# A change to a kernel

A Trainium2 kernel in Tile. Each change is traced through the code before it is run; then its result is given, and at the end why.

## The inputs

From the reference program:

~~~python
D_MODEL = 1024
BATCH = 1
SEQ = 1024
DEPTH = 1
M_HEADS = 4
M_HEAD_DIM = D_MODEL // M_HEADS
M_WIDTH = M_HEADS * M_HEAD_DIM
M_CONV = 4
M_CHUNK = 128
R_HEAD_DIM = 64
R_WIDTH = D_MODEL
R_HEADS = R_WIDTH // R_HEAD_DIM
R_DECAY_RANK = 64
R_AAA_RANK = 64
R_GATE_RANK = 128
R_GN_EPS = 64e-5
D_FF = 128 * ((8 * D_MODEL // 3 + 127) // 128)
LN_EPS = 1e-5
ALPHA = (2 * DEPTH) ** 0.25
BETA = (8 * DEPTH) ** -0.25
R_COLS = 3 * R_WIDTH + R_DECAY_RANK + R_AAA_RANK + R_GATE_RANK
W_IN_SPLITS = (M_WIDTH, M_WIDTH, M_WIDTH, M_WIDTH, M_HEADS, M_HEADS, R_COLS, D_MODEL, D_MODEL)
W_IN_COLS = 4 * M_WIDTH + 2 * M_HEADS + R_COLS + 2 * D_MODEL
R_SPLITS = (R_WIDTH, R_WIDTH, R_WIDTH, R_DECAY_RANK, R_AAA_RANK, R_GATE_RANK)
kernel_name = 'hybrid_mlstm_rwkv7_macaron_deepnorm'
_first_inputs = setup_inputs
_narrow_inputs = setup_inputs
~~~

The reference program's inputs, by name, type and shape:

~~~text
x: float32 [1, 1024, 1024]
ffn1_w_gate: float32 [1, 1024, 2816]
ffn1_w_up: float32 [1, 1024, 2816]
ffn1_w_down: float32 [1, 2816, 1024]
ln1_g: float32 [1, 1024]
ln1_b: float32 [1, 1024]
w_in: float32 [1, 1024, 9480]
m_conv_w: float32 [1, 4, 2048]
m_conv_b: float32 [1, 2048]
m_i_bias: float32 [1, 4]
m_f_bias: float32 [1, 4]
m_norm_g: float32 [1, 1024]
r_mu: float32 [1, 3328]
r_w0: float32 [1, 1024]
r_w2: float32 [1, 64, 1024]
r_a0: float32 [1, 1024]
r_a2: float32 [1, 64, 1024]
r_g2: float32 [1, 128, 1024]
r_k_k: float32 [1, 1024]
r_k_a: float32 [1, 1024]
r_r_k: float32 [1, 16, 64]
r_gn_g: float32 [1, 1024]
r_gn_b: float32 [1, 1024]
w_branch_a: float32 [1, 1024, 1024]
w_branch_b: float32 [1, 1024, 1024]
w_out: float32 [1, 1024, 1024]
ln2_g: float32 [1, 1024]
ln2_b: float32 [1, 1024]
ffn2_w_gate: float32 [1, 1024, 2816]
ffn2_w_up: float32 [1, 1024, 2816]
ffn2_w_down: float32 [1, 2816, 1024]
ln3_g: float32 [1, 1024]
ln3_b: float32 [1, 1024]
~~~

## The kernel

This version passes the check below. Parts that the changes do not touch are left out, as marked.

~~~python
import math
from contextlib import ExitStack, contextmanager
import concourse.bass as bass
import concourse.tile as tile
from concourse import mybir
from concourse.masks import make_identity
F32 = mybir.dt.float32
F32R = mybir.dt.float32r
I32 = mybir.dt.int32
AF = mybir.ActivationFunctionType
ALU = mybir.AluOpType
AX = mybir.AxisListType
PSUM = bass.MemoryType.PSUM
P = 128
T = 1024
D = 1024
NK = D // P
DFF = 2816
NF = DFF // P
ALPHA = 2.0 ** 0.25
LN_EPS = 1e-5
DECAY = math.exp(-0.5)
ALL = slice(None)
LOW = 100000
MAGIC = float(0x5F3759DF)
class Net:
    def __init__(self, ctx, tc, ins, out):
        self.ctx, self.tc, self.nc, self.I, self.out = ctx, tc, tc.nc, ins, out
        tp = lambda **kw: ctx.enter_context(tc.tile_pool(**kw))
        self.cp = tp(name="cp", bufs=1)
        self.gp = {}
        self.sp = self.rp = self.ep = self.wp = None
        self.pp = tp(name="pp", bufs=1, space=PSUM)
        self.dp = tp(name="dp", bufs=1, space=bass.MemoryType.DRAM)
        self.n = 0
    def nm(self, s):
# ... lines 37 to 43 stand in the diff
    def shared(self, name, tags):
        with self.pool(name) as p:
            self.gp.update((t, p) for t in tags)
# ... lines 47 to 53 stand in the diff
            yield
    def s(self, tag, shape, dt=F32, bufs=2):
        if tag in self.GLOBAL:
            return self.gp[tag].tile(shape, dt, tag=tag, bufs=self.GLOBAL[tag], name=self.nm(tag))
        return self.sp.tile(shape, dt, tag=tag, bufs=bufs, name=self.nm(tag))
    def unit(self, shape=(P, T), dt=F32, tag="u"):
        return self.s(tag, list(shape), dt, bufs=self.UB)
    def half(self, shape=(P, 512), tag="v"):
        return self.s(tag, list(shape), bufs={"v": self.VB, "h": 6, "pj": 4, "vv": 2, "bv": 3}[tag])
    def low(self):
        return self.tc.high_priority(offset=-LOW)
    def high(self, n):
        return self.tc.high_priority(offset=n)
    @contextmanager
    def phase(self, name, UB=1, VB=2, MT="v", side=None):
        self.UB, self.VB, self.MT = UB, VB, MT
        with self.pool(name, side) as self.sp:
            yield
    def ps(self, tag, shape=(P, 512)):
        return self.pp.tile(list(shape), F32, tag=tag, bufs={"a": 1, "g": 2, "b": 2, "c": 2, "d": 1}[tag],
                            name=self.nm("ps" + tag))
    def consts(self):
        nc = self.nc
        self.ident = self.cp.tile([P, P], F32, name="ident")
        make_identity(nc, self.ident)
    def consts2(self):
        nc = self.nc
# ... lines 81 to 85 left out
        self.same = self.cp.tile([P, P], F32R, name="same")
# ... lines 87 to 90 left out
        for e in range(2):
            for sl in range(2):
                strict = sl == 1 - e
                for half in range(2):
                    r = self.smask[64 * half:64 * half + 64, e, 64 * sl:64 * sl + 64]
                    nc.gpsimd.affine_select(r, r, pattern=[[1, 64]], compare_op=ALU.is_gt if strict else ALU.is_ge,
                                            fill=0.0, base=0, channel_multiplier=-1)
    def split(self, src, hi, lo, hi_eng="act", lo_eng="pool"):
        nc = self.nc
        if hi_eng == "act":
            nc.scalar.copy(hi, src)
        else:
            nc.vector.tensor_copy(hi, src)
        eng = nc.gpsimd if lo_eng == "pool" else nc.vector
        eng.tensor_tensor(lo, src, hi.bitcast(F32), op=ALU.subtract)
    def load_w(self, w, c0, k0=0, nk=NK, cols=P, lo_eng="pool", alt=""):
        hl = [self.s("w" + alt, [P, nk, cols], F32R) for _ in range(2)]
        n = 512 // cols
        for k in range(0, nk, n):
            raw = self.s("raw" + alt, [P, n, cols])
            r0 = (k0 + k) * P
            self.nc.sync.dma_start(raw, w[r0:r0 + n * P, c0:c0 + cols].rearrange("(k p) c -> p k c", p=P))
            self.split(raw, *self.cut(hl, ALL, slice(k, k + n)), lo_eng=lo_eng)
        return hl
    def mm3(self, out, a, b, first, last, more=False):
        for i, (u, v) in enumerate(((0, 0), (0, 1), (1, 0))):
            self.nc.tensor.matmul(out, a[u], b[v], start=first and i == 0, stop=last and i == 2, skip_group_check=more)
    @staticmethod
    def cut(pair, *idx):
        return tuple(t[idx] for t in pair)
    def rsqrt(self, v, y, shape, neg=False):
        nc = self.nc
        t = self.s("rst", list(shape), bufs=4)
        nc.vector.tensor_scalar(y.bitcast(I32), v.bitcast(I32), -0.5, MAGIC, op0=ALU.mult, op1=ALU.add)
        for _ in range(3):
# ... lines 126 to 128 left out
    def to_T(self, nat, tt, xT, banks="ad"):
        nc = self.nc
        for q in range(NK // 4):
            pt = self.ps(banks[q])
            for j in range(4):
                k = 4 * q + j
                nc.tensor.transpose(pt[:, j * P:(j + 1) * P], nat[:, k * P:(k + 1) * P], self.ident)
            hi, lo = (t[:, 4 * q:4 * q + 4, tt % 4 * P:(tt % 4 + 1) * P] for t in xT[tt // 4])
            p3 = pt.rearrange("p (k t) -> p k t", t=P)
            nc.scalar.copy(hi, p3)
            nc.vector.tensor_tensor(lo, p3, hi.bitcast(F32), op=ALU.subtract)
    def new_xT(self):
        return [self.s("xT", [P, NK, 512], F32R) for _ in range(2)]
    def x_at(self, xT, k, t0, n):
        h, o = t0 // 512, t0 % 512
        return tuple(t[:, k, o:o + n] for t in xT[h])
    def bcast_row(self, v, tag):
        t = self.s(tag, [P, D], bufs=1)
        self.nc.sync.dma_start(t, v[0:1, :].to_broadcast([P, D]))
        return t
    def big(self, pool):
        return pool.tile([P, NK, 512], F32R, tag=self.nm("xq"), bufs=1, name=self.nm("xq"))
    @staticmethod
    def halves(hl):
        return [tuple(t[:, 4 * c:4 * c + 4] for t in hl) for c in range(2)]
    def put(self, cmb, p, t, bank):
        nc = self.nc
        pt = self.ps(bank)
        for k in range(4):
            nc.tensor.transpose(pt[:, k * P:(k + 1) * P], t[:, k * P:(k + 1) * P], self.ident)
        hi, lo = (c[:, :, p * P:(p + 1) * P] for c in cmb)
        p3 = pt.rearrange("p (k t) -> p k t", t=P)
        nc.scalar.copy(hi, p3)
        nc.vector.tensor_tensor(lo, p3, hi.bitcast(F32), op=ALU.subtract)
    def put_sums(self, cmb, p, a1, a2, s1):
        tt_ = self.nc.vector.tensor_tensor
        self.put(cmb[0], p, a1[0], "a")
        tt_(s1, a2[0], a2[1], op=ALU.add)
        tt_(a2[0], a1[0], a2[0], op=ALU.subtract)
        self.put(cmb[1], p, a1[1], "c")
        tt_(a1[0], s1, a1[0], op=ALU.subtract)
        self.put(cmb[2], p, a1[0], "d")
        self.put(cmb[3], p, a2[0], "c")
        tt_(a1[1], a1[1], a1[0], op=ALU.subtract)
        self.put(cmb[4], p, s1, "a")
        self.put(cmb[5], p, a2[1], "c")
        self.put(cmb[6], p, a1[1], "d")
    def prod(self, ps, w, x, first, cs):
        for k in range(4):
            self.mm3(ps[:, cs], self.cut(w, ALL, k), self.cut(x, ALL, k, cs), first and k == 0, k == 3, not first)
    def raws(self, pre, f, k0, names=("gate", "up")):
        out = []
        for n in names:
            raw = self.ring("rw")
            self.nc.sync.dma_start(raw.rearrange("p (k c) -> p k c", c=P),
                                   self.I[f"{pre}_w_{n}"][0][k0 * 512:(k0 + 1) * 512, f * P:(f + 1) * P]
                                   .rearrange("(k p) c -> p k c", p=P))
            out.append(raw)
        return out
    def cut_w(self, t):
        hl = self.ring("wr"), self.ring("wr")
        self.split(t, *hl)
        return [x.rearrange("p (k c) -> p k c", c=P) for x in hl]
    def weights(self, b11, b12, b21, b22):
        sub = lambda o, a, b: self.nc.vector.tensor_tensor(o, a, b, op=ALU.subtract)
        t1, t2, t3, t4 = (self.ring("tw") for _ in range(4))
        out = {}
        out[0] = self.cut_w(b11)
        sub(t1, b12, b11)
        sub(t2, b22, t1)
        out[2] = self.cut_w(t2)
        out[1] = self.cut_w(b21)
        sub(t3, b22, b12)
        out[3] = self.cut_w(t3)
        out[4] = self.cut_w(t1)
        sub(t4, b21, t2)
        out[5] = self.cut_w(t4)
        out[6] = self.cut_w(b22)
        return out
    def gate_up(self, cmb, f, ws, hD, c0=0, c1=512):
        nc = self.nc
        cs = slice(c0, c1)
        add = lambda o, a, b: nc.vector.tensor_tensor(o, a[:, cs], b, op=ALU.add)
        pr = lambda ps, i, first: self.prod(ps, ws[i], cmb[i], first, cs)
        p1, sg0, u2, u3, up1, sg1, up0 = (self.ring("e", c1 - c0) for _ in range(7))
        X, Y, Z = self.ps("g"), self.ps("b"), self.ps("c")
# ... lines 215 to 222 stand in the diff
        add(u2, Y, p1)
        pr(X, 1, False)
        nc.scalar.activation(sg0, X[:, cs], AF.Silu)
        pr(Y, 3, False)
        add(u3, Y, p1)
        pr(Z, 4, True)
        add(up1, Z, u3)
        pr(Y, 5, False)
        add(sg1, Y, p1)
        nc.scalar.activation(sg1, sg1, AF.Silu)
        nc.vector.scalar_tensor_tensor(up1, sg1, 0.5, up1, op0=ALU.mult, op1=ALU.mult)
        store(1, up1)
        pr(Z, 6, False)
        add(up0, Z, u2)
        nc.vector.scalar_tensor_tensor(up0, sg0, 0.5, up0, op0=ALU.mult, op1=ALU.mult)
# ... lines 238 to 304 stand in the diff
                    nc.vector.scalar_tensor_tensor(yd, yd, ALPHA, acc[j][c], op0=ALU.mult, op1=ALU.add)
                if t0 == 6:
# ... lines 307 to 331 stand in the diff
            self.mv = self.s("lnmv", [P, 2, 2], bufs=2)
        st = self.s("lnst", [P, 2, 6], bufs=2)
        for i in range(2):
            nc.vector.bn_stats(st[:, i], y[tt][:, i * 512:(i + 1) * 512])
        nc.vector.bn_aggr(self.mv[:, tt % 2], st)
        nb = self.s("lnn", [P, 1], bufs=2)
        nc.vector.tensor_scalar(nb, self.mv[:, tt % 2, 0:1], -1.0, None, op0=ALU.mult)
        nc.scalar.activation(y[tt], y[tt], AF.Identity, bias=nb)
        nc.vector.tensor_tensor(y[tt], y[tt], gb, op=ALU.mult)
        if tt % 2 == 0:
            return
        v = self.s("lnv", [P, 2], bufs=2)
        r = self.s("lnr", [P, 2], bufs=2)
        nc.vector.tensor_scalar(v, self.mv[:, :, 1], 1.0, LN_EPS, op0=ALU.mult, op1=ALU.add)
        self.rsqrt(v, r, (P, 2))
        for i in range(2):
            t = y[tt - 1 + i]
            nc.vector.scalar_tensor_tensor(t, t, r[:, i:i + 1], bb, op0=ALU.mult, op1=ALU.add)
            then(tt - 1 + i)
    def vectors(self):
        nc, I = self.nc, self.I
        spec = [("r_mu", 26), ("r_a0", 8), ("r_w0", 8), ("r_k_k", 8), ("r_k_a", 8), ("r_r_k", 8), ("r_gn_g", 8), ("r_gn_b", 8),
                ("m_conv_b", 16), ("m_norm_g", 8), ("m_conv_w", 64)]
        self.V = {}
        cols = []
        cur, used, start = None, 0, 0
        for name, n in spec:
            if cur is None or used + n > P:
                cur = [len(cols), 0, []]
                cols.append(cur)
                used = 0
            cur[2].append((name, n, used))
            used += n
            cur[1] = used
        for gi, used, items in cols:
            nat = self.s("vnat", [P, P], bufs=1)
            for name, n, o in items:
                src = I[name][0]
                if name == "m_conv_w":
                    src = src.rearrange("j (k p) -> (j k) p", p=P)
                elif name == "r_r_k":
                    src = src.rearrange("(k a) p -> k (a p)", a=2)
                else:
                    src = src.rearrange("(k p) -> k p", p=P)
                nc.sync.dma_start(nat[o:o + n, :], src)
# ... lines 377 to 389 left out
    def proj_many(self, xT, items, w=None, alts=None, halves=(0, 1), ps=None, lo_eng="pool"):
        w = self.I["w_in"][0] if w is None else w
        alts = alts or [""] * len(items)
        ws = [self.load_w(w, c0, lo_eng=lo_eng, alt=alt) for (c0, _), alt in zip(items, alts)]
        for hh in halves:
            for wt, alt, (_, evict) in zip(ws, alts, items):
                p = self.ps(ps or ("g" if alt else "a"))
                for k in range(NK):
                    self.mm3(p, self.cut(wt, ALL, k), self.x_at(xT, k, hh * 512, 512), k == 0, k == NK - 1)
                evict(hh, p)
    def shifted(self, c0, mi, tag="v"):
# ... lines 401 to 404 left out
        def evict(hh, p):
            s = self.half(tag=tag)
# ... lines 407 to 412 left out
            outs.append(s)
        return (c0, evict), outs
    R0 = 4104
    def rwkv_small(self, x1T):
# ... lines 417 to 427 left out
        self.gdD, self.wadD = self.dram("gdD", P), self.dram("wadD", 2 * P)
        i0, wa = self.shifted(self.R0 + 3072, 24)
        i1, gd = self.shifted(self.R0 + 3200, 25)
        self.proj_many(x1T, [i0, i1], alts=["", "f"])
        for hh in range(2):
            sl = slice(hh * 512, hh * 512 + 512)
            nc.scalar.activation(wa[hh][0:64], wa[hh][0:64], AF.Tanh)
            hi, lo = (self.s("v", [P, 512], F32R, bufs=self.VB) for _ in range(2))
            self.split(wa[hh], hi, lo, lo_eng="dve")
            for i, (t, r) in enumerate(((hi, 0), (lo, 0), (lo, 64), (hi, 64))):
                nc.sync.dma_start(self.wadD[64 * i:64 * i + 64, sl], t[r:r + 64].bitcast(F32))
            nc.scalar.activation(gd[hh], gd[hh], AF.Sigmoid)
            nc.sync.dma_start(self.gdD[:, sl], gd[hh])
    def rwkv_prep(self, x1T, p):
        nc, I, V = self.nc, self.I, self.V
        csl = slice(p * P, (p + 1) * P)
        raw = self.half([P, 4, P])
        for i, w in enumerate((I["r_w2"], I["r_a2"])):
            for j in range(2):
                nc.sync.dma_start(raw[64 * j:64 * j + 64, i], w[0][:, csl])
        wah = self.s("wah", [P, 2, P], F32R, bufs=1)
        wal = self.wal
        nc.vector.tensor_copy(wah, raw[:, 0:2])
        for i in range(2):
            r = slice(64 * i, 64 * i + 64)
            nc.vector.tensor_tensor(wal[r, i], raw[r, i], wah[r, i].bitcast(F32), op=ALU.subtract)
        o = dict(p=p, wah=wah, wal=wal)
        def proj(j):
            it, outs = self.shifted(self.R0 + 1024 * j + p * P, 8 * j + p, "vv" if j == 2 else "pj")
            self.proj_many(x1T, [it])
# ... lines 458 to 461 left out
    def rwkv_half(self, o, hh):
        nc, V, v = self.nc, self.V, self.half
# ... lines 464 to 472 left out
        sl = slice(hh * 512, hh * 512 + 512)
        AR = self.s("AR", [P, 4, 256], bufs=3)
# ... lines 475 to 493 left out
        wad = [self.s("v", [P, 512], F32R, bufs=self.VB) for _ in range(2)]
        for i in range(2):
            nc.gpsimd.dma_start(wad[i], self.wadD[i * P:(i + 1) * P, sl])
# ... lines 497 to 505 left out
        for c in (slice(j * P, j * P + P) for j in range(4)):
# ... lines 507 to 510 left out
        A = other(AR)
        nc.vector.tensor_tensor(A[:, :, :, 1:], c4(nkn)[:, :, :, 1:], c4(Pd)[:, :, :, :63], op=ALU.mult)
        nc.gpsimd.tensor_scalar(A[:, :, :, 0:1], c4(nkn)[:, :, :, 0:1], 1.0, None, op0=ALU.mult)
# ... lines 514 to 523 left out
        hi, lo = (self.s("v", [P, 512], F32R, bufs=self.VB) for _ in range(2))
        self.split(t1, hi, lo, lo_eng="dve")
        pq = self.ps("b")
        nc.tensor.matmul(pq, self.same, hi, start=True, stop=False)
        nc.tensor.matmul(pq, self.same, lo, start=False, stop=True)
        bv = self.half(tag="bv")
        nc.vector.tensor_tensor(bv, pq, o["V"][hh], op=ALU.mult)
        return dict(u=2 * p + hh, p=p, hh=hh, AR=AR, BK=BK, PC=PC, bv=bv, vv=o["V"][hh])
    def rwkv_scores(self, o):
        nc = self.nc
        AR, BK = o["AR"], o["BK"]
        SC = o["SC"] = self.s("SC", [P, 2, 4, 2, P], bufs=2)
        for i in range(2):
            pts = [self.ps("b"), self.ps("b")]
            for j in range(4):
                n2, e = 2 * i + j // 2, j % 2
                for h in range(2):
                    hs = slice(64 * h, 64 * h + 64)
                    nc.tensor.matmul(pts[h][:, j * P:(j + 1) * P], BK[hs, n2, e * P:(e + 1) * P],
                                     AR[hs, n2, e * P:(e + 1) * P], start=True, stop=True)
# ... lines 544 to 548 left out
        LD, XD = (self.dp.tile([32, 32, 32], F32, tag=t_, bufs=3, name=self.nm(t_)) for t_ in ("LD", "XD"))
        for q in range(4):
            e = 1 - q // 2
            src = SC[32 * q:32 * q + 32, e, :, :, 32 * q:32 * q + 32]
            nc.sync.dma_start(LD[8 * q:8 * q + 8].rearrange("m s t -> s m t"), src.rearrange("s n h t -> s (n h) t"))
# ... lines 554 to 557 left out
        for g in range(4):
            gs = slice(32 * g, 32 * g + 32)
# ... lines 560 to 563 left out
        for s in range(31):
            J, n = s // 4 + 1, 31 - s
            row = L0[:, s:s + 1, s + 1:] if s < 16 else L1[:, s - 16:s - 15, s - 15:]
            if J <= 2:
                for j in range(J):
                    xs = X[:, j, s + 1:]
                    nc.vector.scalar_tensor_tensor(xs, row[:, 0], X[:, j, s:s + 1], xs, op0=ALU.mult, op1=ALU.add)
                continue
            tv = tmp[:, :J * n].rearrange("p (c t) -> p c t", t=n)
            nc.vector.tensor_tensor(tv, row.to_broadcast([P, J, n]),
# ... lines 574 to 585 left out
    def rwkv_inverse(self, o):
        nc = self.nc
        SC, XD = o["SC"], o["XD"]
# ... lines 589 to 602 left out
        for e in range(2):
            hs = slice(64 * (1 - e), 64 * (1 - e) + 64)
            nc.vector.transpose(XN[hs], x4(e)[hs, :, 0:32])
        YB = XN
        pt = self.ps("b", (P, 8, 64))
        for e in range(2):
            q0 = 2 * (1 - e)
            r0, r1 = slice(32 * q0, 32 * q0 + 32), slice(32 * q0 + 32, 32 * q0 + 64)
# ... lines 611 to 615 left out
        for e in range(2):
            q0 = 2 * (1 - e)
            r0, r1 = slice(32 * q0, 32 * q0 + 32), slice(32 * q0 + 32, 32 * q0 + 64)
# ... lines 619 to 621 left out
    def rwkv_chain(self, o):
        nc = self.nc
        AR, SC, BN, UV, XT, PC = (o[k] for k in ("AR", "SC", "BN", "UV", "XT", "PC"))
        H = [slice(0, 64), slice(64, 128)]
# ... lines 626 to 654 left out
    def rwkv_out(self, o):
        nc = self.nc
        SC, UV, AR = (o[k] for k in ("SC", "UV", "AR"))
        Y = o["Y"] = AR[:, :, 0:P].rearrange("p n (h v) -> p n h v", v=64)
        H = [slice(0, 64), slice(64, 128)]
        py = self.ps("b", (P, 4, 2, 64))
# ... lines 661 to 667 left out
    def rwkv_post(self, o):
        nc, V = self.nc, self.V
        p, hh, Y = (o[k] for k in ("p", "hh", "Y"))
        g2 = self.s("g2", [P, P], bufs=1)
        nc.sync.dma_start(g2, self.I["r_g2"][0][:, p * P:(p + 1) * P])
        sl = slice(hh * 512, hh * 512 + 512)
# ... lines 674 to 697 left out
        gd = self.half()
        nc.sync.dma_start(gd, self.gdD[:, sl])
        nc.tensor.matmul(pg, g2, gd, start=True, stop=True)
        nc.vector.scalar_tensor_tensor(z, z, V["r_gn_b"][:, p:p + 1], pg, op0=ALU.add, op1=ALU.mult)
        nc.scalar.dma_start(self.yrD[p * P:(p + 1) * P, sl], z)
    def dram(self, name, rows, cols=T):
        return self.dp.tile([rows, cols], F32, tag=name, name=name)
    def conv_proj(self, x1T, i):
# ... lines 706 to 718 left out
        self.proj_many(x1T, [(i * P, evict)], alts=["f"])
    def raw_proj(self, x1T, c0, dst):
# ... lines 721 to 725 left out
        self.proj_many(x1T, [(c0, evict)], alts=["f"])
    def v_proj(self, x1T, h):
        nc = self.nc
        ws = [self.load_w(self.I["w_in"][0], 2048 + 256 * h, k0=4 * j, nk=4, cols=256, alt="f") for j in range(2)]
        for q in range(2):
            ps = [self.ps("g", (P, 2, 256)) for _ in range(2)]
            for j in range(2):
                for i in range(4):
                    for k in range(4):
                        self.mm3(ps[i // 2][:, i % 2], self.x_at(x1T, 4 * j + k, (4 * q + i) * P, P), self.cut(ws[j], ALL, k),
# ... lines 736 to 741 left out
    def fillers(self, x1T):
        self.qkD, self.vD, self.moD = self.dram("qkD", 2048), self.dram("vD", 1024), self.dram("moD", 1024)
        self.gD = self.dram("gD", 2048)
# ... lines 745 to 750 left out
        return [kinds[k].pop(0) for k in 8 * "cm" + 4 * "cv" + 4 * "c" + 16 * "g"]
# ... lines 752 to 754 left out
    def mlstm_gates(self, x1T):
        nc, I = self.nc, self.I
        tmp = self.half([P, 16, 8, 4])
        free = list(range(16))
        sm = lambda keep=None: self.cp.tile([P, 8, 4], F32, name=keep) if keep else tmp[:, free.pop()]
        raw = self.s("raw", [P, NK, 36])
        nc.gpsimd.memset(raw, 0.0)
        src = I["w_in"][0]
        for j in range(2):
            nc.sync.dma_start(raw[:, :, 32 * j:32 * j + 4],
                              src[:, 4096 + 4 * j:4100 + 4 * j].rearrange("(k p) c -> p k c", p=P))
        w = self.s("w", [P, NK, 100], F32R)
        self.split(raw, w[:, :, 0:36], w[:, :, 64:100])
        nc.scalar.copy(w[:, :, 36:64], raw[:, :, 4:32])
        bias = self.cp.tile([100, 1], F32, name="mbias")
        nc.gpsimd.memset(bias, 0.0)
        nc.sync.dma_start(bias[0:4], I["m_i_bias"].rearrange("o h -> h o"))
        nc.sync.dma_start(bias[32:36], I["m_f_bias"].rearrange("o h -> h o"))
        ii, lf = sm(), sm()
        cst = self.half([P, 4, P])
# ... lines 775 to 780 left out
        for hh in range(2):
            p = self.ps("a")
            for k in range(NK):
# ... lines 784 to 786 left out
                nc.tensor.matmul(p[0:100], w[:, k], xh, start=k == 0, stop=k == NK - 1)
                if k == 0:
                    nc.tensor.matmul(p[0:36], w[:, k, 0:36], xl, start=False, stop=False)
            g = self.half([100, 512])
# ... lines 791 to 798 left out
        e, w1, ln, t = (sm() for _ in range(4))
# ... lines 800 to 820 left out
        def rows(a, c):
            nb = self.half([P, 4, P])
            nc.vector.tensor_copy(nb, b1(a, c))
            pr = self.ps("b", (P, 4, P))
            for h in range(4):
                nc.tensor.transpose(pr[:, h], nb[:, h], self.ident)
            return pr
        self.rows = rows
        cmb = cm.rearrange("p (o s) -> p o s", o=1).to_broadcast([P, 4, P])
        for c in range(8):
            pr = rows(u, c)
            dm = self.half([P, 4, P])
            tt_(dm, pr, cmb, op=ALU.add)
# ... lines 834 to 855 left out
    def mlstm_init(self):
        self.C = [self.s(f"C{h}", [P, 2, 257], bufs=1) for h in range(4)]
        self.hmD = self.dram("hmD", 1024)
        self.cmT = self.s("cmT", [P, P], bufs=1)
        self.causal(self.cmT, -1, [[1, P]])
    def mlstm_chunk(self, c):
        nc, V = self.nc, self.V
        u, mu, sin, flo, wk, dC = (self.mg[k] for k in ("u", "mu", "sin", "flo", "wk", "dC"))
        tsl = slice(c * P, (c + 1) * P)
        sc1 = lambda t, h: t[:, c, h:h + 1]
        qT, kT, mo = (self.s(n, [P, NK, P], bufs=2) for n in ("qT", "kT", "mo"))
        for t_, src in ((qT, self.qkD[0:1024, tsl]), (kT, self.qkD[1024:2048, tsl]), (mo, self.moD[:, tsl])):
            nc.sync.dma_start(t_, src.rearrange("(k p) t -> p k t", p=P))
# ... lines 869 to 874 left out
        nc.gpsimd.tensor_tensor(mo, mo, V["m_norm_g"].rearrange("p (k o) -> p k o", o=1).to_broadcast([P, NK, P]),
                                op=ALU.mult)
        pr = self.rows(mu, c)
        E = self.half([P, 4, P])
# ... lines 879 to 897 left out
        for h in range(4):
# ... lines 899 to 909 left out
            if c < 7:
                for j in range(2):
                    pc = self.ps("ad"[j])[:, :257]
# ... lines 913 to 943 left out
    def load_T(self, src, xT, rows=None, cols=None):
        n = cols if rows is None else rows
        raw = self.s("rT", [P, T], bufs=3)
        if rows is not None:
            self.nc.sync.dma_start(raw, src[rows * P:(rows + 1) * P, :])
            for hh in range(2):
                self.split(raw[:, hh * 512:hh * 512 + 512], *(t[:, rows] for t in xT[hh]), lo_eng="dve")
        else:
            raw = raw.rearrange("p (k t) -> p k t", t=P)
            self.nc.sync.dma_start(raw, src[:, cols * P:(cols + 1) * P].rearrange("(k p) t -> p k t", p=P))
            c = slice(cols % 4 * P, (cols % 4 + 1) * P)
            self.split(raw, *(t[:, :, c] for t in xT[cols // 4]), lo_eng="dve")
    def gated(self, i, g0, evict):
        nc = self.nc
        def ev(hh, p):
            sl = slice(hh * 512, hh * 512 + 512)
            g = self.half(tag=self.MT)
            nc.sync.dma_start(g, self.gD[g0 + i * P:g0 + (i + 1) * P, sl])
            nc.scalar.activation(g, g, AF.Sigmoid)
            nc.vector.tensor_tensor(g, p, g, op=ALU.mult)
            evict(sl, g)
        return i * P, ev
    def branch_b(self, xT, js):
        its = [self.gated(i, 1024, lambda sl, g, i=i: self.nc.sync.dma_start(self.mbD[i * P:(i + 1) * P, sl], g)) for i in js]
        self.proj_many(xT, its, self.I["w_branch_b"][0], alts=["", "f"], ps="g", lo_eng="dve")
    def branch_a(self, i, evict):
        nc = self.nc
        def ev(sl, g):
            m = self.half(tag=self.MT)
            nc.sync.dma_start(m, self.mbD[i * P:(i + 1) * P, sl])
# ... lines 974 to 1021 stand in the diff
            gbb.extend((net.bcast_row(ins["ln1_g"], "lng"), net.bcast_row(ins["ln1_b"], "lnb")))
            net.consts2()
        def fin1(tt, y):
            if tt % 4 == 0:
                x1T.append(net.new_xT())
            net.layer_norm(tt, y, *gbb, lambda t: done1(t, y))
        def done1(tt, y):
            nc.sync.dma_start(x1D[row(tt), :], y[tt])
            net.to_T(y[tt], tt, x1T)
        ctx.enter_context(net.pool("pad", "right")).tile([P, 8], F32, tag="pad", bufs=1, name="pad")
        x, h1, h2 = ins["x"][0], net.dram("h1", DFF), net.dram("h2", DFF)
        gx, gw, xs = ExitStack(), ExitStack(), ExitStack()
        with net.rings("R1"):
            with net.pool("W1") as net.wp, net.pool("X1") as xp, net.pool("E1", "right") as net.ep:
# ... lines 1036 to 1086 stand in the diff
                    f()
        pr = net.rwkv_prep(x1T, 0)
        units = [net.rwkv_half(pr, 0)]
        net.mlstm_gates(x1T)
        units.append(net.rwkv_half(pr, 1))
        net.rwkv_scores(units[0])
        net.rwkv_inverse(units[0])
        net.rwkv_scores(units[1])
        for u in range(16):
            if u % 2 == 0 and u < 14:
                pr = net.rwkv_prep(x1T, u // 2 + 1)
            with net.high(3000):
                net.rwkv_chain(units[u])
                with tc.issue_after(units[u]["last"].ins):
                    net.rwkv_out(units[u])
            if u % 2 and u < 14:
                units.append(net.rwkv_half(pr, 1))
            if u < 15:
                with net.high(2000):
                    net.rwkv_inverse(units[u + 1])
            if u % 2 == 0 and u < 14:
                units.append(net.rwkv_half(pr, 0))
            if u < 14:
                with net.high(3000):
                    net.rwkv_scores(units[u + 2])
            net.rwkv_post(units[u])
    with net.phase("C", UB=1, VB=5, MT="h"):
        net.mlstm_init()
        yrT = [net.new_xT() for _ in range(2)]
        for k in range(NK):
# ... lines 1117 to 1137 stand in the diff
        'ln3_g', 'ln3_b']
_OUTS = [((1, T, D), 'float32')]
def kernel(**inputs):
    import numpy as _np
    import concourse.bacc as _bacc
    import concourse.tile as _tile
    from concourse import mybir as _mybir
    from concourse.bass_utils import run_bass_kernel_spmd as _run
    nc = _bacc.Bacc("TRN2", target_bir_lowering=False, num_devices=1)
    arrays, args = {}, {}
    for name in _INS:
        a = _np.ascontiguousarray(inputs[name])
        arrays[f"in_{name}_dram"] = a
        args[name] = nc.dram_tensor(f"in_{name}_dram", a.shape, _mybir.dt.from_np(a.dtype), kind="ExternalInput").ap()
    outs = []
    for i, (shape, dtype) in enumerate(_OUTS):
        dt = _mybir.dt.from_np(_np.dtype(dtype))
        outs.append(nc.dram_tensor(f"out_{i}_dram", shape, dt, kind="ExternalOutput").ap())
    with _tile.TileContext(nc) as tc:
        build(tc, args, outs[0])
    r = _run(nc, [arrays], core_ids=[0])
    return r.results[0]["out_0_dram"]
~~~

## The check

Each version is built for the chip and then run in the instruction-level simulator with its race detector on. The run must end, and the outputs must be finite and agree with the reference within bounds. A version can fail by a data race, a semaphore race, a deadlock, NaN or inf, wrong values, a read of memory that it has not written, or a refusal by the build. The simulator fills memory that was never written with NaN and refuses most reads of bytes that still belong to an earlier tile. Tile gives a tile its slot at its first write; tiles of one tag take their slots in the order in which the code first writes them, while other ready work may be reordered; a deadlock over slots is found when the kernel is built.

## Change 1, to the kernel above

~~~diff
--- before.py
+++ after.py
@@ -37,7 +37,7 @@
         self.n += 1
         return f"{s}_{self.n}"
     GLOBAL = {"xT": 4, "raw": 2, "w": 4, "rawf": 2, "wf": 4, "f": 2, "bnd3": 2}
-    RING = {"rw": (8, F32), "tw": (6, F32), "wr": (14, F32R), "e": (14, F32)}
+    RING = {"rw": (8, F32), "tw": (6, F32), "wr": (14, F32R), "e": (14, F32), "hr": (4, F32)}
     def pool(self, name, side=None):
         return self.tc.tile_pool(name=name, bufs=1, side=side, reuse_waits="tile")
     @contextmanager
@@ -47,7 +47,8 @@
             yield
     def ring(self, tag, n=512):
         bufs, dt = self.RING[tag]
-        return {"e": self.ep, "wr": self.wp}.get(tag, self.rp).tile([P, 512], dt, tag=tag, bufs=bufs, name=self.nm(tag))[:, :n]
+        w = 384 if tag == "hr" else 512
+        return {"e": self.ep, "wr": self.wp}.get(tag, self.rp).tile([P, w], dt, tag=tag, bufs=bufs, name=self.nm(tag))[:, :n]
     @contextmanager
     def rings(self, name):
         with self.pool(name, "right") as self.rp:
@@ -215,8 +216,7 @@
         hv = hD[f * P:(f + 1) * P, :].rearrange("r (p e t) -> r e p t", e=2, t=P)
         dma = (nc.scalar if f == NF - 1 else nc.sync).dma_start
         def store(e, t):
-            for p in range(c0 // P, c1 // P):
-                dma(hv[:, e, p], t[:, p * P - c0:(p + 1) * P - c0])
+            dma(hv[:, e, c0 // P:c1 // P], t.rearrange("r (p t) -> r p t", t=P))
         pr(X, 0, True)
         nc.scalar.copy(p1, X[:, cs])
         pr(Y, 2, True)
@@ -238,67 +238,72 @@
         store(0, up0)
     def gate_first(self, pre, src, cmb, hD):
         nc = self.nc
-        B = []
-        def pair(p):
-            a = [[self.ring("e") for _ in range(2)] for _ in range(2)]
+        B, A = [], []
+        pair = lambda p: self.put_sums(cmb, p, *A[p], self.ring("tw"))
+        for p in range(4):
+            if p == 3:
+                pair(0)
+            A.append([[self.ring("e") for _ in range(2)] for _ in range(2)])
             for e in range(2):
                 for c in range(2):
-                    nc.sync.dma_start(a[e][c], src[(2 * p + e) * P:(2 * p + e + 1) * P, c * 512:(c + 1) * 512])
+                    nc.sync.dma_start(A[p][e][c], src[(2 * p + e) * P:(2 * p + e + 1) * P, c * 512:(c + 1) * 512])
             if p < 2:
                 B.extend(self.raws(pre, 0, p))
-            self.put_sums(cmb, p, *a, self.ring("tw"))
-        pair(0)
         pair(1)
         ws = self.weights(*B)
         self.gate_up(cmb, 0, ws, hD, 0, 256)
         pair(2)
         pair(3)
         self.gate_up(cmb, 0, ws, hD, 256, 512)
-        self.gate_rest(pre, cmb, hD, 1)
+        return self.gate_rest(pre, cmb, hD, 1)
     def gate_rest(self, pre, cmb, hD, f0):
+        wd = self.I[f"{pre}_w_down"][0]
         for f in range(f0, NF):
             ws = self.weights(*(self.raws(pre, f, 0) + self.raws(pre, f, 1)))
+            if f == NF - 1:
+                ahead = [self.row_load(wd, hD, 0, 3, i) for i in range(2)]
             if f == 0:
                 self.gate_up(cmb, f, ws, hD, 0, 256)
                 self.gate_up(cmb, f, ws, hD, 256, 512)
             else:
                 self.gate_up(cmb, f, ws, hD)
-    def down_all(self, pre, src, hD, ln_cb, hook=None):
-        nc = self.nc
-        wd = self.I[f"{pre}_w_down"][0]
-        y, late = [], []
+        return ahead
+    def row_load(self, wd, hD, t0, n, f):
+        hr, raws = self.ring("hr", n * P), [self.ring("rw") for _ in range(2)]
+        self.nc.sync.dma_start(hr, hD[f * P:(f + 1) * P, t0 * P:(t0 + n) * P])
+        for c in range(2):
+            self.loaded = self.nc.sync.dma_start(raws[c], wd[f * P:(f + 1) * P, c * 512:(c + 1) * 512])
+        return hr, raws
+    def down_all(self, wd, nf, src, hD, ln_cb, hook=None, ahead=()):
+        nc = self.nc
+        y, late, ahead = [], [], list(ahead)
         if self.wp is self.sp:
             self.ring("wr")
-        for tag, shape, bufs in (("lng", [P, D], 1), ("hr", [P, 384], 4), ("lnb", [P, D], 1)):
-            self.s(tag, shape, bufs=bufs)
         for t0, n in ((0, 3), (3, 3), (6, 2)):
             acc = [[self.ps(tag) for _ in range(2)] for tag in "gbc"[:n]]
-            for f in range(NF):
-                hr = self.s("hr", [P, 384], bufs=4)[:, :n * P]
-                nc.sync.dma_start(hr, hD[f * P:(f + 1) * P, t0 * P:(t0 + n) * P])
+            for f in range(nf):
+                hr, raws = ahead.pop(0) if ahead else self.row_load(wd, hD, t0, n, f)
+                if (t0, f) == (6, 17):
+                    self.held = self.loaded
                 h = self.ring("wr", n * P), self.ring("wr", n * P)
                 self.split(hr, *h, lo_eng="dve")
                 ds = []
                 for c in range(2):
-                    raw = self.ring("rw")
-                    dma = nc.sync.dma_start(raw, wd[f * P:(f + 1) * P, c * 512:(c + 1) * 512])
-                    if (t0, f) == (6, 17):
-                        self.loaded = dma
                     d = self.ring("wr"), self.ring("wr")
-                    self.split(raw, *d, lo_eng="dve")
+                    self.split(raws[c], *d, lo_eng="dve")
                     ds.append(d)
-                if f == 4 and t0 == 0 and hook:
+                if f == min(4, nf // 4) and t0 == 0 and hook:
                     hook()
-                if f % 3 == 2 and late:
+                if (f % 3 == 2 if nf == NF else f % 2) and late:
                     late.pop(0)()
-                if f == 12:
+                if f == nf // 2:
                     for tt in range(t0, t0 + n):
                         t = self.unit()
                         nc.sync.dma_start(t, src[tt * P:(tt + 1) * P, :])
                         y.append(t)
                 for j in range(n):
                     for c in range(2):
-                        self.mm3(acc[j][c], self.cut(h, ALL, slice(j * P, (j + 1) * P)), ds[c], f == 0, f == NF - 1)
+                        self.mm3(acc[j][c], self.cut(h, ALL, slice(j * P, (j + 1) * P)), ds[c], f == 0, f == nf - 1)
             for j in range(n):
                 for c in range(2):
                     yd = y[t0 + j][:, c * 512:(c + 1) * 512]
@@ -307,25 +312,6 @@
                     ln_cb(t0 + j, y)
                 else:
                     late.append(lambda tt=t0 + j: ln_cb(tt, y))
-    def load_row(self, w, f, lo_eng="pool"):
-        raw = self.unit()
-        self.nc.sync.dma_start(raw, w[f * P:(f + 1) * P, :])
-        hl = self.unit(dt=F32R), self.unit(dt=F32R)
-        self.split(raw, *hl, lo_eng=lo_eng)
-        return hl
-    def down(self, hs, ds, y, first, tts, cb, t0=0):
-        nc = self.nc
-        for tt in tts:
-            for dhf in range(2):
-                dsl = slice(dhf * 512, dhf * 512 + 512)
-                po = self.ps("c")
-                for j in range(len(hs)):
-                    self.mm3(po, self.cut(hs[j], ALL, slice((tt - t0) * P, (tt - t0 + 1) * P)), self.cut(ds[j], ALL, dsl),
-                             j == 0, j == len(hs) - 1)
-                yd = y[tt][:, dsl]
-                nc.vector.scalar_tensor_tensor(yd, yd, ALPHA if first else 1.0, po, op0=ALU.mult, op1=ALU.add)
-            if cb:
-                cb(tt)
     def layer_norm(self, tt, y, gb, bb, then):
         nc = self.nc
         if tt % 2 == 0:
@@ -974,48 +960,17 @@
             nc.vector.tensor_tensor(g, g, m, op=ALU.add)
             evict(sl, g)
         return self.gated(i, 0, ev)
-    def mix_first(self, xT, i):
-        it = self.branch_a(i, lambda sl, g: self.nc.sync.dma_start(self.mgD[i * P:(i + 1) * P, :], g))
-        self.proj_many(xT, [it], self.I["w_branch_a"][0], alts=["f" if i % 2 else ""], halves=(0,), ps="g", lo_eng="dve")
-    def mix_out(self, hT, y, ln_cb, load_y):
-        nc = self.nc
-        def hl():
-            t = self.unit(dt=F32R)
-            return t[:, 0:512], t[:, 512:1024]
-        def merge(hh, js, ps):
-            hs = [hl() for _ in js]
-            self.proj_many(hT, [self.branch_a(j, lambda sl, g, h=h: self.split(g, *h, lo_eng="dve"))
-                                for j, h in zip(js, hs)], self.I["w_branch_a"][0], ["", "f"], halves=(hh,), ps=ps, lo_eng="dve")
-            return hs
-        def rows(g):
-            return [self.load_row(self.I["w_out"][0], j, "dve") for j in (2 * g, 2 * g + 1)]
-        def merged(g):
-            hs = [hl() for _ in range(2)]
-            for j, h in zip((2 * g, 2 * g + 1), hs):
-                m = self.half(tag=self.MT)
-                nc.sync.dma_start(m, self.mgD[j * P:(j + 1) * P, :])
-                self.split(m, *h, lo_eng="dve")
-            return hs
-        first = rows(0), merged(0)
-        load_y(0)
-        early = {(0, 3): merge(0, (6, 7), "g"), (1, 0): merge(1, (0, 1), "b")}
-        for hh in range(2):
-            for g in range(NK // 2):
-                if hh == g == 0:
-                    ds, hs = first
-                else:
-                    ds = rows(g)
-                    hs = early.get((hh, g)) or (merge(1, (2 * g, 2 * g + 1), "g") if hh else merged(g))
-                if (hh, g) == (0, 3):
-                    load_y(1)
-                self.down(hs, ds, y, g == 0, range(4 * hh, 4 * hh + 4), ln_cb if g == NK // 2 - 1 else None, 4 * hh)
+    def mix(self, xT, js, halves=(0,)):
+        its = [self.branch_a(j, lambda sl, g, j=j: self.nc.sync.dma_start(self.mgD[j * P:(j + 1) * P, sl], g)) for j in js]
+        alts = ["", "f"] if len(js) == 2 else ["f" if js[0] % 2 else ""]
+        self.proj_many(xT, its, self.I["w_branch_a"][0], alts, halves=halves, ps="g", lo_eng="dve")
 def build(tc, ins, out):
     with ExitStack() as ctx:
         net = Net(ctx, tc, ins, out)
         nc = tc.nc
         net.consts()
         x1D, x2D = (net.dp.tile([T, D], F32, tag=n, name=n) for n in ("x1D", "x2D"))
-        net.yrD, net.mbD, net.mgD = net.dram("yrD", 1024), net.dram("mbD", 1024), net.dram("mgD", 768, 512)
+        net.yrD, net.mbD, net.mgD = net.dram("yrD", 1024), net.dram("mbD", 1024), net.dram("mgD", 1024)
         row = lambda tt: slice(tt * P, (tt + 1) * P)
         x1T, gbb = [], []
         def hook1():
@@ -1036,51 +991,47 @@
                 d = net.big(xp)
                 s4 = d[:, 0:4], d[:, 4:8]
                 (a22, s1), (s3, a12), (s2, a11) = (net.halves([net.big(xp) for _ in range(2)]) for _ in range(3))
-                net.gate_first("ffn1", x, [a11, a12, s2, s3, s1, a22, s4], h1)
+                ahead = net.gate_first("ffn1", x, [a11, a12, s2, s3, s1, a22, s4], h1)
             gx.enter_context(net.shared("gx", ("xT",)))
             gw.enter_context(net.shared("gw", [t for t in net.GLOBAL if t != "xT"]))
             with net.phase("A", UB=6, side="right"):
                 net.wp = net.sp
-                net.down_all("ffn1", x, h1, fin1, hook1)
+                net.down_all(ins["ffn1_w_down"][0], NF, x, h1, fin1, hook1, ahead)
         middle(net, ins, x1T, x1D)
-        y, gb2 = [], []
-        def load_ln():
-            gb2.extend((net.bcast_row(ins["ln2_g"], "lng"), net.bcast_row(ins["ln2_b"], "lnb")))
-        def load_y(hh):
-            for tt in range(4 * hh, 4 * hh + 4):
-                nc.sync.dma_start(y[tt], x1D[row(tt), :])
-        def fin2(tt):
-            net.layer_norm(tt, y, *gb2, lambda t: nc.sync.dma_start(x2D[row(t), :], y[t]))
+        gw.close()
+        gb2, gb3 = [], []
         c2 = slice(0, 512), slice(512, 1024)
-        with net.phase("D", UB=10, VB=5, side="right"):
-            load_ln()
-            v = [net.half() for _ in range(5)]
-            yt = [net.s("y", [P, D], bufs=8) for _ in range(8)]
-            y.extend(yt[4:] + yt[:4])
-            net.mix_out(net.hmT, y, fin2, load_y)
-            a, b = net.new_xT(), net.new_xT()
-            gw.close()
+        def rows(v):
+            return net.bcast_row(ins[v + "_g"], "lng"), net.bcast_row(ins[v + "_b"], "lnb")
+        def fin2(tt, y):
+            net.layer_norm(tt, y, *gb2, lambda t: done2(t, y))
+        def done2(tt, y):
+            nc.sync.dma_start(x2D[row(tt), :], y[tt])
+            if tt % 2:
+                net.put_sums(cmb, tt // 2, *([t[:, c] for c in c2] for t in y[tt - 1:tt + 1]), net.ring("tw"))
+        with net.rings("R2"):
             xp = xs.enter_context(net.pool("X2"))
-            (a11, a12), (s2, s3), (s1, a22) = net.halves(a), net.halves(b), net.halves([net.big(xp) for _ in range(2)])
+            (a11, a12), (s2, s3) = (net.halves(net.new_xT()) for _ in range(2))
+            s1, a22 = net.halves([net.big(xp) for _ in range(2)])
             d = net.big(xp)
             cmb = [a11, a12, s2, s3, s1, a22, (d[:, 0:4], d[:, 4:8])]
-            for p in range(4):
-                net.put_sums(cmb, p, *([y[2 * p + e][:, c] for c in c2] for e in range(2)), net.half())
-        with net.rings("R2"):
-            net.wp = net.rp
-            with net.pool("E2", "right") as net.ep:
-                net.gate_rest("ffn2", cmb, h2, 0)
+            with net.phase("O", UB=5, side="right"):
+                net.wp = net.sp
+                net.down_all(ins["w_out"][0], NK, x1D, net.mgD, fin2, lambda: gb2.extend(rows("ln2")))
+            with net.pool("E2", "right") as net.ep, net.pool("W2", "right") as net.wp:
+                ahead = net.gate_rest("ffn2", cmb, h2, 0)
             xs.close()
             with net.phase("F", UB=6, side="right"):
-                gb3 = []
-                net.down_all("ffn2", x2D, h2,
+                gb3.extend(rows("ln3"))
+                net.wp = net.sp
+                net.down_all(ins["ffn2_w_down"][0], NF, x2D, h2,
                              lambda tt, y: net.layer_norm(tt, y, *gb3, lambda t: nc.sync.dma_start(out[0, row(t), :], y[t])),
-                             lambda: gb3.extend((net.bcast_row(ins["ln3_g"], "lng"), net.bcast_row(ins["ln3_b"], "lnb"))))
+                             None, ahead)
         gx.close()
 def middle(net, ins, x1T, x1D):
     nc, tc = net.nc, net.tc
     with net.phase("B", VB=4):
-        with tc.issue_after(net.loaded.ins):
+        with tc.issue_after(net.held.ins):
             net.rwkv_small(x1T)
             with net.low():
                 for f in net.fillers(x1T):
@@ -1117,21 +1068,25 @@
             net.load_T(net.yrD, yrT, rows=k)
         for c in range(4):
             net.mlstm_chunk(c)
-        hmT = net.hmT = [net.new_xT()]
+        hmT = [net.new_xT()]
         with net.low():
             for i in range(0, NK, 2):
                 net.branch_b(yrT, (i, i + 1))
             for c in range(4):
                 net.load_T(net.hmD, hmT, cols=c)
             for i in range(4):
-                net.mix_first(hmT, i)
+                net.mix(hmT, (i,))
         for c in range(4, 8):
             net.mlstm_chunk(c)
         for i in range(4, 6):
-            net.mix_first(hmT, i)
+            net.mix(hmT, (i,))
         hmT.append(net.new_xT())
         for c in range(4, 8):
             net.load_T(net.hmD, hmT, cols=c)
+    with net.phase("D", VB=6):
+        net.mix(hmT, (6, 7))
+        for j in range(0, NK, 2):
+            net.mix(hmT, (j, j + 1), (1,))
 _INS = ['x', 'ffn1_w_gate', 'ffn1_w_up', 'ffn1_w_down', 'ln1_g', 'ln1_b', 'w_in', 'm_conv_w', 'm_conv_b', 'm_i_bias',
         'm_f_bias', 'm_norm_g', 'r_mu', 'r_w0', 'r_w2', 'r_a0', 'r_a2', 'r_g2', 'r_k_k', 'r_k_a', 'r_r_k', 'r_gn_g',
         'r_gn_b', 'w_branch_a', 'w_branch_b', 'w_out', 'ln2_g', 'ln2_b', 'ffn2_w_gate', 'ffn2_w_up', 'ffn2_w_down',
~~~

### Trace

1. The diff, hunk by hunk.
 - RING gains "hr" (4 slots); `ring` gives it width 384. This is pool `rp`, 6 KiB.
 - `store` in `gate_up`: one DMA over p instead of a loop.
 - `gate_first`: loads of the four pairs are hoisted, `pair(0)` sits at p == 3. Tags "e" (14), "rw" (8), "tw" (6).
 - `gate_rest`: two `row_load`s at f == NF - 1, returned as `ahead`.
 - `down_all`: takes `wd`, `nf`, `ahead`; the pop rule, hook trip and y-load trip depend on nf. Tags "u", "wr", "rw", "hr"; banks g, b, c.
 - `load_row`, `down`, `mix_first`, `mix_out` go; `mix` is new; `mgD` becomes 1024 by 1024.
 - `build`: phases "O" and "F" with rings R2; `done2` calls `put_sums` inside `down_all`. `middle`: `held`, phase "D".

2. `store`. `hv[:, e, c0 // P:c1 // P]` has axes r, p, t. For c0=0, c1=256 it is [128, 2, 128]; for a full call [128, 4, 128]. `t.rearrange("r (p t) -> r p t", t=P)` is the same shape, since `t` comes from `ring("e", c1 - c0)`. The last dim is contiguous and the partitions are in dim 0. The same bytes go to the same places as under the loop. Closed.

3. `gate_first`, tag "e". Trips p = 0, 1, 2 write 12 tiles. At p = 3, `pair(0)` is written first, then four more: tiles 13 and 14 take free slots, 15 and 16 wait for two of A[0]. The last accessors of A[0] are in `pair(0)`, already in the code, and it needs "tw", banks a, c, d and `cmb`, none of which wait for A[3]. `pair(1)` follows. `gate_up(…, 0, 256)` then wants seven "e" tiles while A[2] and A[3] hold eight, so six slots remain. First writes come as p1, u2, sg0, u3, up1, sg1, up0. By `add(up0, Z, u2)`, p1 has had its last read in `add(sg1, Y, p1)`, so a slot frees for the seventh. Closed.

4. `ahead`. At f = 21, `row_load(wd, hD, 0, 3, i)` for i = 0, 1 reads rows 0:256 of hD, columns 0:384. Those rows were stored by `gate_up` at f = 0 and 1, earlier in code, and Tile tracks the DRAM tile. Slots: hr 2 of 4, rw 4 of 8 beyond the four raws of f = 21, whose readers in `weights` are already written. `down_all` pops them at (0, 0) and (0, 1). `rp` is the same pool (R1 or R2) throughout. Closed.

5. `held`. `(t0, f) == (6, 17)` occurs in the ffn1 call, where nf = 22, and `ahead` is long empty, so `row_load` has just set `self.loaded`. `middle` runs afterwards. Closed.

6. `mgD`. `mix` writes rows j, columns `sl`. Half 0: j = 0..3 and 4, 5 in C, then 6, 7 in D. Half 1: all of 0..7 in D. That is all 1024 by 1024 before w_out reads `hD[f * P:(f + 1) * P, ...]`. hmT[1] is loaded before D. The four new "xT" tiles are first written by `put`, and the readers of hmT come earlier in code. Closed.

7. Space. During gate 1: rp 16+12+6 = 34 KiB, W1 28, X1 7 x 16 = 112, E1 28: 202 KiB = 206,848 bytes, plus pad and `cp`. In O: rp 34, gx 64, X2 48, wr 28, u 20, two rows 8: again 202 KiB, plus about half a KiB of LN tiles and `cp`. Against about 208 KiB, about 6,000 bytes are left for those. The `cp` total cannot be formed, since its allocations are partly left out. Open, with some risk of H.

8. `down_all` for w_out, with nf = 8. Block 0 (t0=0, n=3): hook at f == min(4, 2) = 2; y0, y1, y2 are loaded at f == 4. At its end, yd is computed and three `ln_cb` go into `late`. Tag "u" in phase O is used only by y, and `UB=5` gives 5 slots.

9. Block 1 (t0=3, n=3). `acc` takes `"gbc"[:3]`, two tiles each. `ps` has "c": 2, so both c banks are held by acc[2] from the f = 0 matmuls until the evictions after f = 7. Pop condition: nf != NF, so `f % 2`. f = 1 runs `ln_cb(0)`, which returns on even tt. f = 3 runs `ln_cb(1)`, which normalises both and calls `done2(0)`, then `done2(1)`. The latter has tt % 2 true and calls `put_sums(cmb, 0, …)` on y0 and y1.

10. Does `put_sums` need a bank that acc holds? Its second put is `self.put(cmb[1], p, a1[1], "c")`, and cmb[3] and cmb[5] use "c" too. The first write of that c tile stands after acc[2]'s first writes in code order, so it must wait for one of acc[2]'s two tiles to be released. In ffn1 the same moment calls `to_T` with banks "ad", which avoids this. A wait alone is not a deadlock; what acc[2] waits for decides.

11. What releases acc[2]? The eviction `scalar_tensor_tensor(yd, yd, ALPHA, acc[j][c], …)` with j = 2, so yd is y[3 + 2] = y5. y5 must have been loaded. At f == 4 y3, y4, y5 are first written: y0, y1, y2 hold three slots, y3 and y4 take the remaining two, and y5 needs the slot of y0, y1 or y2.

12. Can one of those be released first? y0 is a1 and y1 is a2 in `put_sums`. a1[1] is read by the put into "c", and written and read again at its end; a2[1] is read by `put(cmb[5], …, "c")`. So neither is released before a c bank is granted. y2 is finished only by `ln_cb(3)` and `done2(3)`, whose `put_sums` also needs c tiles that come after those of pair 0 in the tag's order. So no slot exists for y5.

13. The cycle: the y5 load waits for the slot of y0 or y1; that waits for pair 0's puts into "c"; those wait for the release of acc[2]; that waits for the eviction that reads y5. Reordering does not help: within a tag the first writes keep code order (acc[2] before the puts, y4 before y5), and the rest are data dependences. Could acc[2]'s two tiles be released singly? c = 0 and c = 1 both write into y5, so neither can go. One more u slot would have let y5 in, but the phase says `UB=5`.

14. Remaining places. The mix in D uses "v" with 6 slots and bank g, with `alts` of matching length. X2 is closed after E2 and W2. R2 stays open over O and F. `gb2` is filled by the hook at f = 2 of block 0, before the first `fin2` at block 1. Nothing further is found.

15. Weighing. The cycle of step 13 is certain on any schedule, and a cycle over slots shows when the kernel is built. The unformed space sum of step 7 is the only competitor that could stop the build otherwise, and it is only possible. The forecast is a deadlock in phase O, between the "c" banks and the "u" slots.

Verdict before the run: it deadlocks (chance of passing: 4 in 100).

### Result

The version deadlocked.

~~~text
DeadlockException: Deadlock detected!
Tile u_4075_22229 (needed by I-22230, InstDMACopy from kernel.py::302) is waiting for a slot of tag 'u' of pool 'O' (bufs=5); all of that tag's slots are held by u_3976_21830, u_3977_21832, u_3978_21834, u_4073_22225, u_4074_22227.
Tile psc_4058_22145 (needed by I-22146, InstMatmult from kernel.py::159) is waiting for a slot of tag 'c' of pool 'pp' (bufs=2); all of that tag's slots are held by psc_4010_21972, psc_4011_21973.
Tile rw_4303_23295 (needed by I-23296, InstDMACopy from kernel.py::184) is waiting for a slot of tag 'rw' of pool 'R2' (bufs=8); all of that tag's slots are held by rw_4229_22889, rw_4230_22891, rw_4231_22893, rw_4232_22895, rw_4271_23145, rw_4272_23147, rw_4273_23149, rw_4274_23151.
If the tiles on a line above must be live at the same time, raise bufs= for their tag or give some of them another tag.
  line 1111, in kernel: with _tile.TileContext(nc) as tc:
~~~

## Trying a fix

Steps 10 to 13 found this: psc_4058_22145, a put's transpose, waits for the two "c" banks of acc[2], and u_4075_22229, which is y5, waits behind five "u" tiles. Puts that use only "a" and "d" break the cycle without more SBUF.

~~~diff
--- before.py
+++ after.py
@@ -167,11 +167,11 @@
         tt_(s1, a2[0], a2[1], op=ALU.add)
         tt_(a2[0], a1[0], a2[0], op=ALU.subtract)
-        self.put(cmb[1], p, a1[1], "c")
+        self.put(cmb[1], p, a1[1], "d")
         tt_(a1[0], s1, a1[0], op=ALU.subtract)
         self.put(cmb[2], p, a1[0], "d")
-        self.put(cmb[3], p, a2[0], "c")
+        self.put(cmb[3], p, a2[0], "a")
         tt_(a1[1], a1[1], a1[0], op=ALU.subtract)
         self.put(cmb[4], p, s1, "a")
-        self.put(cmb[5], p, a2[1], "c")
+        self.put(cmb[5], p, a2[1], "d")
         self.put(cmb[6], p, a1[1], "d")
     def prod(self, ps, w, x, first, cs):
~~~

Pair 0 can finish while acc[2] holds "c", so y0 and y1 free slots for y5 and y6; pair 1, written at f = 1 of the last block, frees one for y7. Five "u" slots then suffice. `gate_first` also accepts the two banks, since `gate_up` uses g, b and c. No space is added, but the total of step 7 stays open, and a fault after phase O may have been hidden. Chance of passing: 83 in 100.

The patched version passed the check.

The run confirms that the build ends with five "u" slots and that no later fault was hidden; the patched version was not run on a chip. The patch cures the fault for the check. It gives up bank "c" for the puts of `gate_first` too, so consecutive puts share "d" or "a". The other place is `UB=5`: a sixth slot costs 4 KiB of the about 6,000 bytes that step 7 leaves for the LN tiles, pad and `cp`, whose lines are partly left out; no run shows that it fits.

## Why change 1 failed

The rule that decides the case comes from the check's text: tiles of one tag are first written in code order, so a put written after the `acc` tiles cannot overtake them for a "c" bank, nor can a later y tile pass an earlier one. Before the change, the `put_sums` calls for ffn2 ran in phase D after `mix_out` had ended, with no accumulator open and eight "y" slots. The callbacks of ffn1 used only banks a and d.

On a chip. The build stops while the instructions are being ordered, so no program exists and nothing reaches a chip.

The trace in hindsight. The forecast was right. Steps 9 to 13 decided it, and they hold.

The sum of step 7 for phase O recounts correctly: 34 + 64 + 48 + 28 + 20 + 8 = 202 KiB, with "hr" as 6 KiB of rp and each "xT" slot as 16 KiB.

The space doubt of step 7 rested on left-out `cp` lines; the patched version, with the same pools and slot counts, passed, which settles that phase O fits. The rw line of the message was not forecast; it is likely a consequence, since later loads wait behind the stopped block and the line was gone once the cycle was cured.

To carry over. When a callback that takes PSUM tiles is moved inside an accumulation loop, check whether its bank tags are held by the open accumulators. If they are, the tiles needed to evict those accumulators must be able to get slots before the callback ends.
